# A change to a kernel

A Trainium2 kernel in raw Bass. Each change is traced through the code before it is run; then its result is given, and at the end why.

## The inputs

From the reference program:

~~~python
D_MODEL = 1024
BATCH = 1
SEQ = 1024
DEPTH = 2
N_MIXERS = 4
BLOCK = 128
CONV_K = 4
ROPE_THETA = 10000.0
EPS = 1e-6
LN_EPS = 1e-5
DEEPNORM_ALPHA = (2 * DEPTH) ** 0.25
DEEPNORM_BETA = (8 * DEPTH) ** -0.25
GDN_HEADS = 8
GDN_DK = 128
GDN_DV = 128
GDN_CHUNK = 64
GDN_QK = GDN_HEADS * GDN_DK
GDN_V = GDN_HEADS * GDN_DV
GDN_CONV = 2 * GDN_QK + GDN_V
GDN_IN = GDN_CONV + GDN_V + 2 * GDN_HEADS
SWA_HEADS = 16
SWA_KV_HEADS = 2
SWA_HD = 64
SWA_WINDOW = 128
SWA_Q = SWA_HEADS * SWA_HD
SWA_KV = SWA_KV_HEADS * SWA_HD
SWA_IN = SWA_Q + 2 * SWA_KV + SWA_Q
FOX_HEADS = 16
FOX_HD = 64
FOX_W = FOX_HEADS * FOX_HD
FOX_IN = 4 * FOX_W + FOX_HEADS
MLSTM_HEADS = 8
MLSTM_DQK = 64
MLSTM_DV = 128
MLSTM_CHUNK = 64
MLSTM_QKW = MLSTM_HEADS * MLSTM_DQK
MLSTM_V = MLSTM_HEADS * MLSTM_DV
MLSTM_IN = 2 * MLSTM_QKW + 3 * MLSTM_V + 2 * MLSTM_HEADS
kernel_name = "hybrid_interleaved_gdn_swa_fox_mlstm"
~~~

The reference program's inputs, by name, type and shape:

~~~text
x: float32 [1, 1024, 1024]
a_w_in: float32 [1, 1024, 4112]
a_conv: float32 [1, 4, 3072]
a_a_log: float32 [1, 8]
a_dt_bias: float32 [1, 8]
a_norm_g: float32 [1, 128]
a_w_out: float32 [1, 1024, 1024]
b_w_in: float32 [1, 1024, 2304]
b_sinks: float32 [1, 16]
b_w_out: float32 [1, 1024, 1024]
c_w_in: float32 [0, 1024, 4112]
c_f_bias: float32 [0, 16]
c_q_norm: float32 [0, 64]
c_k_norm: float32 [0, 64]
c_w_out: float32 [0, 1024, 1024]
d_w_in: float32 [0, 1024, 4112]
d_conv: float32 [0, 4, 1024]
d_gate_bias: float32 [0, 16]
d_norm_g: float32 [0, 128]
d_w_out: float32 [0, 1024, 1024]
ln_g: float32 [2, 1024]
ln_b: float32 [2, 1024]
~~~

## The kernel

This version passes the check below. Parts that the changes do not touch are left out, as marked.

~~~python
from contextlib import ExitStack
import numpy as np
import concourse.bass as bass
from concourse import mybir
F32 = mybir.dt.float32
F32R = mybir.dt.float32r
ALU = mybir.AluOpType
ACT = mybir.ActivationFunctionType
P = 128
SEQ = 1024
DM = 1024
NT = SEQ // P
NK = DM // P
# ... lines 14 to 18 left out
GH = 8
CONV_K = 4
QKV_TILES = 3 * GH
TILES = QKV_TILES + GH
GDN_IN = 4112
GATE_COL = 128 * TILES
QKV_GROUPS = 2 * QKV_TILES
SH = 16
HD = 64
KVH = 2
SWA_Z0 = 1280
SCALE = HD ** -0.5
UNITS = SH // 4 * NT
WR = 9
SLICES = 2 * NK
TOKEN_BANKS = (0, 1, 6, 7)
LOGIT_BANKS = ((2, 3), (1, 4))
GATE_BANK, VALUE_BANK, PROB_BANK = 0, 5, 6
PAIRS = UNITS // 2
PASSES = 3
GROUP = NK * PASSES
STEP = 3
AT_ROOTS, AT_SCALE, AT_OUT = 0.1277, 0.1535, 0.215
AT_VALUES = 0.2498
AT_TOKEN = (0.2269, 0.2663)
AT_MATRIX, AT_MATRIX_STEP = 0.2837, 0.0233
AT_BLOCKS, AT_INVERSE, AT_INVERSE_STEP = 0.4843, 0.504, 0.0197
AT_SCAN, AT_SCAN_STEP = 0.5696, 0.0238
LAST_BLOCKS, LAST_INVERSE, LAST_SCAN, LAST_SCAN_STEP = 0.2209, 0.3486, 0.4255, 0.0229
# ... lines 48 to 63 stand in the diff
    elif p == GH:
        groups = list(range(QKV_GROUPS, QKV_GROUPS + GATE_SPLIT))
    elif p == GH + 1:
        groups = list(range(QKV_GROUPS + GATE_SPLIT, 2 * TILES))
    else:
        groups = []
    last = 2 * TILES - 2
    events = []
    for i, g in enumerate(groups):
        t0 = GROUP * i
        for q in range(0, GROUP, STEP):
            events.append((t0 + q, 0, ("mm", g, q)))
        end = t0 + GROUP - 0.5
        events.append((end, 1, ("end", g, 0)))
        if g % 2 == 0 and g // 2 + 1 < TILES:
            events.append((t0 + 6.6, 1, ("weights", g // 2 + 1, 0)))
            if g // 2 + 2 < TILES:
                events.append((t0 + 15.9, 1, ("fetch", g // 2 + 2, 0)))
        if g % 2 == 0 and g // 2 + 1 < TILES:
            events.append((t0 + 6.8, 1, ("low", g // 2 + 1, 0)))
        for k in range(CONV_K if g < QKV_GROUPS else 2):
            if g < last:
                events.append((end + 0.58 + k * 6.95, 2, ("piece", g, k)))
            elif k == 0:
                events.append((end + 0.2, 2, ("piece", g, k)))
    span = GROUP * max(len(groups), 1)
    slots = []
    if 0 <= p - 3 < GH or 0 <= p - 2 < GH:
        slots += [(AT_ROOTS, ("OF", 0))]
# ... lines 93 to 99 stand in the diff
        slots += [(AT_TOKEN[i], ("T", i)) for i in range(2)]
        slots += [(AT_MATRIX + AT_MATRIX_STEP * c, ("M", c)) for c in range(NT + 1)]
    for r in (p - 3, p - 2):
        if 0 <= r < GH:
            blocks, inverse, scan, step = (AT_BLOCKS, AT_INVERSE, AT_SCAN, AT_SCAN_STEP) if r < GH - 1 else \
                                          (LAST_BLOCKS, LAST_INVERSE, LAST_SCAN, LAST_SCAN_STEP)
            items = [(blocks, ("X", 0))] + [(inverse + AT_INVERSE_STEP * i, ("L", i)) for i in range(4)]
            items += [(scan + step * (3 * c + i), ("ABC"[i], c)) for c in range(NT) for i in range(3)]
            shift = p - 2 - r
            slots += [(at - shift, (n, c, r)) for at, (n, c) in items if 0 <= at - shift < 1]
    for at, item in slots:
        events.append((at * span, 3, (item + (0,))[:3]))
    events.sort(key=lambda e: (e[0] + lag.get(e[2][0], 0.0), e[1]))
    out = [e[2] for e in events]
    if p == GH + 2:
        out += [("piece", last, 1), ("piece", last + 1, 1)]
    return out
PLANS, SCALAR_PLANS, VECTOR_PLANS = ([plan(p, lag) for p in range(GH + 3)] for lag in ({}, LAG_SCALAR, LAG_VECTOR))
class Link:
    def __init__(self, eng, sem):
        self.eng, self.sem, self.n = eng, sem, 0
# ... lines 121 to 125 left out
def hybrid_trunk(nc, x, a_w_in, a_conv, a_a_log, a_dt_bias, a_norm_g, a_w_out, b_w_in, b_sinks, b_w_out,
# ... lines 127 to 129 left out
    w_out = [a_w_out[0], b_w_out[0]]
# ... lines 131 to 134 left out
    ctx = ExitStack()
    with ctx:
        def sem(name):
            return ctx.enter_context(nc.semaphore(name))
        taken = [0]
        def sbuf(stack, name, shape, dt=F32):
            taken[0] += -(-4 * int(np.prod(shape[1:])) // 32) * 32
            return stack.enter_context(nc.sbuf_tensor(name, shape, dt))
# ... lines 143 to 147 left out
        taken[0] = 0
        st = ExitStack()
        qT, kT, k_dec, v_tok, aT, nT = [None] * 3, [None] * 3, [None] * 2, [None] * 2, [None] * 2, [None] * 2
        def ring_buffers(slots, odd):
            for i in slots:
# ... lines 153 to 180 left out
        bias2 = sbuf(st, "bias2", [P, 2, GH])
# ... lines 182 to 184 left out
        sc = {n: sbuf(st, "sc_" + n, [P, GH, NT]) for n in
# ... lines 186 to 189 left out
        spare_at = taken[0]
# ... lines 191 to 194 left out
        gt = gt_room[:, :].rearrange("p (a h c) -> p a h c", a=8, h=GH)
        st.close()
        taken[0] = 0
        st = ExitStack()
        bT = sbuf(st, "bT", [P, NK, SEQ])
        st1 = ExitStack()
# ... lines 201 to 204 left out
        after_projection = taken[0]
        raw_at = 4 * (NK + 2 * (NK - 1)) * DM + 512
        stp = ExitStack()
# ... lines 208 to 210 left out
        room = sbuf(stp, "room", [P, (spare_at - taken[0]) // 4])
# ... lines 212 to 215 left out
        stp.close()
        taken[0] = after_projection
        stz = ExitStack()
        z_hi, z_lo = [None] * 2, [None] * 2
        z_hi[1] = sbuf(stz, "z_hi1", [P, NK, P], F32R)
        z_lo[1] = sbuf(stz, "z_lo1", [P, NK, P], F32R)
        zt = sbuf(stz, "zt", [P, HALF])
        logit_near = sbuf(stz, "logit_near", [P, 2, 4, 2 * P])
        prob = sbuf(stz, "prob", [P, 2, 2, 4, P])
        sm = {n: sbuf(stz, "sm_" + n, [P, 2, 4]) for n in ("max", "neg", "sum", "off", "sink", "den", "rden")}
        room1 = sbuf(stz, "room1", [P, (raw_at - 12 * DM - taken[0]) // 4])
        zg = sbuf(stz, "zg", [P, 3, SEQ])
        z_lo[0] = sbuf(stz, "z_lo0", [P, NK, P], F32R)
        room2 = sbuf(stz, "room2", [P, (spare_at - taken[0]) // 4])
        z_raw = sbuf(stz, "z_raw", [P, NK, P])
        z_hi[0] = sbuf(stz, "z_hi0", [P, NK, P], F32R)
        logit_far = sbuf(stz, "logit_far", [P, 2, 4, 2 * P])
        logit = [(logit_far, logit_near)[u // 2][:, u % 2] for u in range(4)]
        stz.close()
        st1.close()
        st.close()
        taken[0] = 0
        st = ExitStack()
        lng = sbuf(st, "lng", [P, DM])
        lnb = sbuf(st, "lnb", [P, DM])
        xres = sbuf(st, "xres", [P, 2, DM])
# ... lines 242 to 250 stand in the diff
        third = ExitStack()
        beside = sbuf(third, "beside", [P, 96])
        wo_third = sbuf(third, "wo_third", [P, DM])
        third.close()
        taken[0] -= 4 * (96 + DM)
        ws_raw = sbuf(st, "ws_raw", [P, 2, HALF])
        gap = sbuf(st, "gap", [P, (spare_at - taken[0]) // 4])
# ... lines 258 to 265 stand in the diff
        s_small = sem("s_small")
        s_xtr = sem("s_xtr")
        s_xhi = sem("s_xhi")
        s_xlo = sem("s_xlo")
        s_ctr = sem("s_ctr")
        s_cw = sem("s_cw")
        s_wraw = sem("s_wraw")
# ... lines 273 to 278 stand in the diff
        s_ga = sem("s_ga")
        s_gc = sem("s_gc")
        s_gct = sem("s_gct")
        s_gr = sem("s_gr")
        s_gio = sem("s_gio")
        s_halo = sem("s_halo")
        s_evac = sem("s_evac")
        s_tap = sem("s_tap")
        s_th = sem("s_th")
        s_silu = sem("s_silu")
        s_zth = sem("s_zth")
        s_zt = sem("s_zt")
        s_gated = sem("s_gated")
        s_kd = sem("s_kd")
        s_dve = sem("s_dve")
        s_act = sem("s_act")
        s_tr = sem("s_tr")
        s_sq = sem("s_sq")
        s_sk = sem("s_sk")
        s_tev = sem("s_tev")
# ... lines 299 to 316 left out
        s_ks = sem("s_ks")
        s_qs = sem("s_qs")
        s_resid = sem("s_resid")
        s_oq = sem("s_oq")
        s_y = sem("s_y")
        s_vnew = sem("s_vnew")
        s_su = sem("s_su")
        s_av = sem("s_av")
        s_state = sem("s_state")
        s_o = sem("s_o")
        s_sso = sem("s_sso")
        s_of = sem("s_of")
        s_fs = sem("s_fs")
        s_oscaled = sem("s_oscaled")
        s_ot = sem("s_ot")
        s_otev = sem("s_otev")
        L = []
        for i in range(2):
            L.append({n: sem(f"l{i}_{n}") for n in
                      ("ohi", "olo", "wohi", "wolo", "y", "params", "yev", "st", "sqrt", "dve", "ln",
# ... lines 337 to 343 stand in the diff
        q_kvhi = sem("q_kvhi")
        q_kvlo = sem("q_kvlo")
        q_slice = sem("q_slice")
        q_raw = [sem(f"q_raw{i}") for i in range(2)]
        q_hi = sem("q_hi")
        q_lo = sem("q_lo")
        q_group = sem("q_group")
        q_rope = sem("q_rope")
        q_dve = sem("q_dve")
        q_tr = sem("q_tr")
        q_tev = sem("q_tev")
        z_rawd = sem("z_rawd")
        z_his = sem("z_his")
        z_los = sem("z_los")
        z_group = sem("z_group")
        z_th = sem("z_th")
        z_t = sem("z_t")
        s_s = sem("s_s")
        s_logit = sem("s_logit")
        z_slice = sem("z_slice")
# ... lines 364 to 371 left out
        s_bg = sem("s_bg")
# ... lines 373 to 383 left out
        def channel_tile(w):
            return (w % 3) * GH + w // 3 if w < QKV_TILES else w
        @block.sync
        def _(sp):
# ... lines 388 to 392 left out
            for i, buf in enumerate((qT[0], kT[0], qT[1])):
                sp.dma_start(buf[0:CONV_K, :], a_conv[0][:, DM * i:DM * (i + 1)]).then_inc(s_small, 16)
# ... lines 395 to 399 left out
            gc_broadcast(0)
            for h in range(GH):
                sp.wait_ge(s_m, NT * (h + 1))
                for b in range(4):
                    sp.dma_start(blocks_in[h % 2].rearrange("(c b) j i -> b j c i", b=4)[b],
                                 nT[h % 2][32 * b:32 * b + 32, :, 32 * b:32 * b + 32]).then_inc(s_pin, 16)
                if h + 1 < GH:
                    gc_broadcast(h + 1)
                sp.wait_ge(s_pin, 64 * (h + 1))
                sp.dma_start(blocks[:, :, :], blocks_in[h % 2]).then_inc(s_pb, 16)
                sp.wait_ge(s_inv, h + 1)
                sp.dma_start(blocks_out[h % 2], blocks[:, :, :]).then_inc(s_pout, 16)
                sp.wait_ge(s_pout, 16 * (h + 1))
                if h:
                    sp.wait_ge(s_y, NT * h)
                else:
                    sp.wait_ge(s_const, 10)
                for b in range(4):
                    sp.dma_start(xT[32 * b:32 * b + 32, :, 32 * b:32 * b + 32],
                                 blocks_out[h % 2].rearrange("(c b) j i -> b j c i", b=4)[b]).then_inc(s_xt, 16)
# ... lines 420 to 436 stand in the diff
                for t in range(NT):
                    if i == 0:
                        if t >= 2:
                            sp.wait_ge(s["yev"], 2 * (t - 1))
                        sp.dma_start(xres[:, t % 2, :], x[0, t * P:(t + 1) * P, :]).then_inc(s["x"][t % 2], 16)
                        if t == 3 or t == NT - 1:
                            b = t // 4
                            if b:
                                sp.wait_ge(q_kvlo, 1)
                            else:
                                sp.wait_ge(s_gated, 2 * GH)
                            sp.dma_start(kv_raw[:, :, :], wb_tiles[:, 4 * b:4 * b + 4, DM:DM + 2 * P])\
                              .then_inc(q_kvraw, 16)
                    else:
                        sp.wait_ge(s["ln"], t + 1)
                        sp.dma_start(out[0, t * P:(t + 1) * P, :], yr[:, t % 2, :]).then_inc(s["o"][t % 2], 16)
            out_stage(0)
            sp.wait_ge(L[0]["y"], NT)
            sp.dma_start(cosr[:, :, :], rope_cos.rearrange("(t p) d -> p t d", p=P)).then_inc(q_small, 16)
            sp.dma_start(sinr[:, :, :], rope_sin.rearrange("(t p) d -> p t d", p=P)).then_inc(q_small, 16)
# ... lines 457 to 470 left out
            for j in range(2):
                sp.wait_ge(L[1]["o"][j], 16 * NT // 2)
        @block.gpsimd
        def _(pool):
# ... lines 475 to 492 left out
            for h in range(GH):
                if h + 1 < GH:
# ... lines 495 to 506 left out
            pool.wait_ge(L[0]["xlo"], 2 * NT)
# ... lines 508 to 519 left out
            def low_gate(j):
# ... lines 521 to 525 left out
                pool.tensor_tensor(z_lo[j % 2][:, :, :], z_raw[:, :, :], z_hi[j % 2][:, :, :].bitcast(F32),
                                   ALU.subtract).then_inc(z_los, 1)
            def apply_gate(j):
                pool.wait_ge(s_ob, NT // 2 * (j // 2 + 1))
                pool.wait_ge(z_t, 2 * (j + 1))
                pool.tensor_tensor(bT[:, j, :], zg[:, (j + 1) % 3, :], bT[:, j, :], ALU.mult).then_inc(s_bg, 1)
            low_gate(0)
            low_gate(1)
            low_gate(2)
            for j in range(0, NK, 2):
                apply_gate(j)
                apply_gate(j + 1)
                for m in (j + 3, j + 4):
                    if m < NK:
                        low_gate(m)
        @block.tensor
        def _(pe):
            pe.wait_ge(s_const, 6)
            def project(g, q):
                w, b = g // 2, g % 2
                if q == 0:
                    pe.wait_ge(s_whi, w + 2)
                    pe.wait_ge(s_wlo, w + 2)
                    if g >= 0:
                        bank_free(pe, g - 2)
                for i in range(q, q + STEP):
                    k, j = i // PASSES, i % PASSES
                    lhs = (w_hi, w_hi, w_lo)[j][w % 2]
# ... lines 554 to 559 stand in the diff
                pe.wait_ge(s_x[t], 16)
                for b in range(2):
                    n = 2 * t + b
                    if n >= 4:
                        pe.wait_ge(s_xlo, n - 3)
                    for k in range(4):
                        mm = pe.transpose(ps[:, 4 + n % 4, k * P:(k + 1) * P],
                                          tok[:, t, (4 * b + k) * P:(4 * b + k + 1) * P], ident[:, :])
                    mm.then_inc(s_xtr, 1)
            for t in range(NT):
                turn_input(t)
            pe.wait_ge(s_xlo, NT)
            for q in range(0, GROUP, STEP):
                project(-2, q)
            pe.wait_ge(s_small, 96)
            for w in range(QKV_TILES):
                buf = (qT[0], kT[0], qT[1])[w // 8]
                mm = pe.transpose(ps[:, 2, CONV_K * w:CONV_K * (w + 1)], buf[0:CONV_K, (w % 8) * P:(w % 8 + 1) * P],
                                  ident[0:CONV_K, 0:CONV_K])
            mm.then_inc(s_ctr, 1)
            pe.wait_ge(s_xlo, 2 * NT)
# ... lines 581 to 631 left out
            def level(h, i):
                n = nT[h % 2]
                if i == 0:
                    pe.wait_ge(s_xr, h + 1)
                    pe.wait_ge(s_m, NT * min(h + 2, GH))
# ... lines 637 to 664 left out
            def with_state(h, c):
# ... lines 666 to 669 left out
                pe.wait_ge(s_o, NT * h + c)
# ... lines 671 to 685 left out
            def update(h, c):
                pe.wait_ge(s_vnew, NT * h + c + 1)
                if c == 0 and h >= 1:
                    pe.wait_ge(s_o, NT * h)
                if c < NT - 1:
                    pe.matmul(ps[:, 4, 0:P], k_dec[h % 2][:, c, :], v_new[:, :], start=True, stop=True)\
                      .then_inc(s_su, 1)
                pe.matmul(ps[:, 2, P:2 * P], aT[h % 2][:, c, :], v_new[:, :], start=True, stop=True)\
                  .then_inc(s_av, 1)
            def transpose_out(h):
                pe.wait_ge(s_oscaled, h + 1)
                pe.wait_ge(s_m, NT * min(h + 2, GH))
                for b in range(2):
                    for c in range(4):
                        mm = pe.transpose(ps[:, 5 + b, c * P:(c + 1) * P], o_tok[:, 4 * b + c, :], ident[:, :])
                    mm.then_inc(s_ot, 1)
            def out_step(i, t, k):
                for half in range(2):
                    for j in range(PASSES):
                        lhs = (act_hi, act_hi, act_lo)[j]
                        rhs = (wo_hi, wo_lo, wo_hi)[j][k]
                        mm = pe.matmul(ps[:, OUT_BANKS[t] + half, :], lhs[:, k, t * P:(t + 1) * P],
                                       rhs[:, HALF * half:HALF * (half + 1)],
                                       start=(k == 0 and j == 0), stop=(k == NK - 1 and j == PASSES - 1))
                if k == NK - 1:
                    mm.then_inc(L[i]["y"], 1)
            def out_pair(i, k):
# ... lines 713 to 720 stand in the diff
                out_step(i, 1, k)
            for p, events in enumerate(PLANS):
# ... lines 723 to 730 stand in the diff
                        transpose_out(p - 3)
                    elif kind == "M" and a < NT:
                        scores(p - 1, a)
                    elif kind == "L":
                        level(b, a)
                    elif kind == "A":
                        with_state(b, a)
                    elif kind == "B":
                        solve(b, a)
                    elif kind == "C":
                        update(b, a)
            def project_step(n, k):
                bl, t = n // NT, n % NT
                w = (2 * P, HALF, HALF)[bl]
                sl = ((bl - 1) * NK + k) % WR
                hi, lo = (kv_hi[:, k, :], kv_lo[:, k, :]) if bl == 0 else (ws_hi[:, sl, :], ws_lo[:, sl, :])
                if k == 0:
                    if n < 2:
                        pe.wait_ge(L[0]["yev"], 2 * NT)
                        pe.wait_ge(q_kvlo, 2)
                    if bl == 0:
                        pe.wait_ge(L[0]["xlo"], 2 * max(t + 1, NT - 1 if n >= 2 else 0))
# ... lines 753 to 756 left out
                for j in range(PASSES):
                    lhs = (act_hi, act_hi, act_lo)[j]
                    rhs = (hi, lo, hi)[j]
                    mm = pe.matmul(ps[:, TOKEN_BANKS[n % 4], 0:w], lhs[:, k, t * P:(t + 1) * P], rhs,
                                   start=(k == 0 and j == 0), stop=(k == NK - 1 and j == PASSES - 1))
                return mm
            def project_tokens(n):
                for k in range(NK):
                    mm = project_step(n, k)
                mm.then_inc(q_group, 1)
            def out_stage(i):
                s = L[i]
                def turn(t):
                    pe.wait_ge(s["ln"], t + 1)
                    for b in range(2):
                        n = 2 * t + b
                        if n >= 4:
                            pe.wait_ge(s["xlo"], n - 3)
                        elif n >= 2:
                            pe.wait_ge(s["yev"], 6)
                        for k in range(4):
                            mm = pe.transpose(ps[:, 4 + (n + 2) % 4, k * P:(k + 1) * P],
# ... lines 779 to 785 stand in the diff
                        pe.wait_ge(s["yev"], 2 * (before[t] + 1))
                    for k in range(NK):
                        out_step(i, t, k)
                    if i == 0:
                        for u in ((0,), (1,), (2, 3), (4,), (5,), (6,))[t - 2]:
                            turn(u)
                if i == 0:
                    project_tokens(0)
                    project_tokens(1)
                    turn(NT - 1)
            out_stage(0)
            def turn_tokens(n):
                pe.wait_ge(q_rope, n + 1)
                if n >= 2:
                    pe.wait_ge(q_tev, n - 1)
                for c in range(2 if n < NT else 4):
                    mm = pe.transpose(ps[:, 2 + n % 2, c * P:(c + 1) * P], qr[:, n % 2, c * P:(c + 1) * P], ident[:, :])
                mm.then_inc(q_tr, 1)
            last = 2 * NT - 1
            for n in range(2, 3 * NT):
# ... lines 806 to 830 left out
            def project_gate(g, third):
                j, b = g // 2, g % 2
                if third == 0:
                    pe.wait_ge(z_los, j + 1)
                    if g:
                        pe.wait_ge(z_t, g)
                for i in range(8 * third, 8 * third + 8):
                    k, q = i // PASSES, i % PASSES
# ... lines 839 to 844 left out
                    elif g == PAIRS - 1 and q == PASSES - 1:
# ... lines 846 to 871 left out
            for k in range(PAIRS):
# ... lines 873 to 879 left out
                if k + 2 < PAIRS:
# ... lines 881 to 884 left out
        def _(act):
# ... lines 886 to 894 left out
            def high(w):
                act.wait_ge(s_wraw, 16 * (w + 2))
                if w >= 1:
                    act.wait_ge(s_group, 2 * w)
                act.activation(w_hi[w % 2][:, :, :], w_raw[:, :, :], ACT.Copy).then_inc(s_whi, 1)
# ... lines 900 to 902 left out
            for n in range(2 * NT):
                act.wait_ge(s_xtr, n + 1)
                t, b = n // 2, n % 2
                act.activation(act_hi[:, 4 * b:4 * b + 4, t * P:(t + 1) * P],
                               ps[:, 4 + n % 4, :].rearrange("p (k q) -> p k q", k=4), ACT.Copy).then_inc(s_xhi, 1)
# ... lines 908 to 911 left out
            for b in range(2):
                act.wait_ge(s_group, b + 1)
                act.activation(gates[:, HALF * b:HALF * (b + 1)], ps[0:16, b, :], ACT.Copy).then_inc(s_gev, 1)
# ... lines 915 to 925 left out
            def evacuate(g):
                b = g % 2
                act.wait_ge(s_group, g + 3)
# ... lines 929 to 938 left out
                if b:
                    act.wait_ge(s_evac, g)
                    act.activation(xs[:, 1, 0:CONV_K - 1], xs[:, 0, HALF:HALF + CONV_K - 1], ACT.Copy)\
# ... lines 942 to 947 left out
                act.activation(conv[b], ps[:, b, :], ACT.Copy, scale=convw[:, CONV_K - 1, tile:tile + 1])
                act.activation(xs[:, b, CONV_K - 1:], ps[:, b, :], ACT.Copy).then_inc(s_evac, 1)
# ... lines 950 to 954 left out
            def token_major(h, i):
                act.wait_ge(s_tr, 2 * h + i + 1)
                if h >= 2:
                    act.wait_ge(s_av, NT * (h - 1))
                act.activation(v_tok[h % 2][:, 4 * i:4 * i + 4, :],
                               ps[:, 5, :].rearrange("p (c q) -> p c q", c=4), ACT.Copy).then_inc(s_tev, 1)
                for bank, slot, out_sum, done in ((7, 1, "ssk", s_sk), (6, 0, "ssq", s_sq)):
                    if bank == 7:
                        act.wait_ge(s_kd, 2 * h + i + 1)
                    for q in range(4):
                        c = 4 * i + q
                        if NT * h + c:
                            act.wait_ge(done, NT * h + c)
                        act.activation(sq_junk[:, slot, :], ps[:, bank, q * P:(q + 1) * P], ACT.Square,
                                       accum_out=sc[out_sum][:, h, c:c + 1]).then_inc(done, 1)
            def squares(h, c):
                act.wait_ge(s_o, NT * h + c + 1)
                if NT * h + c >= 2:
                    act.wait_ge(s_sso, NT * h + c - 1)
                act.activation(sso_junk[:, c % 2, :], o_tok[:, c, :], ACT.Square, accum_out=sc["sso"][:, h, c:c + 1])\
# ... lines 975 to 981 stand in the diff
                    if k == NK - 1:
                        act.wait_ge(z_group, 2 * NK)
# ... lines 984 to 1001 stand in the diff
                    elif kind == "piece" and a < QKV_GROUPS and b == CONV_K - 2:
                        gate_tanh(a)
                    elif kind == "weights":
                        high(a)
                    elif kind == "fetch":
                        fetch(a)
                    elif kind == "T":
                        token_major(h, a)
                    elif kind == "OF":
                        if o >= 0:
                            act.wait_ge(s_of, o + 1)
                            act.activation(sc["sso"][:, o, :], sc["sso"][:, o, :], ACT.Sqrt).then_inc(s_fs, 1)
                        if o + 1 < GH:
                            act.wait_ge(s_ak, o + 2)
                            act.activation(sc["rk"][:, o + 1, :], sc["rk"][:, o + 1, :], ACT.Sqrt).then_inc(s_rk, 1)
                    elif kind == "OT":
                        for q in range(2):
                            act.wait_ge(s_ot, 2 * o + q + 1)
                            act.activation(tok[:, o, HALF * q:HALF * (q + 1)], ps[:, 5 + q, :], ACT.Copy)\
                               .then_inc(s_otev, 1)
                    elif kind == "M":
# ... lines 1023 to 1027 left out
                    elif kind == "L" and a == 0:
                        act.wait_ge(s_lv, 4 * r + 1)
                        src = ps[:, 6, 0:256].rearrange("p (c j) -> p c j", c=NT)
                        act.activation(uT[32:64, :, 0:32], src[32:64], ACT.Copy)
                        act.activation(uT[96:128, :, 0:32], src[96:128], ACT.Copy).then_inc(s_ut, 1)
                    elif kind == "L" and a == 2:
                        act.wait_ge(s_lv, 4 * r + 3)
                        act.activation(uT[64:128, :, :], ps[64:128, 6, :].rearrange("p (c j) -> p c j", c=NT),
                                       ACT.Copy).then_inc(s_ut, 1)
                    elif kind == "A" and a >= 1:
                        act.wait_ge(s_qs, 7 * r + a)
                        act.activation(q_state[:, :], ps[:, 3, 0:P], ACT.Copy, scale=sc["exp"][:, r, a:a + 1])\
                           .then_inc(s_oq, 1)
                        squares(r, a - 1)
                    elif kind == "B":
                        act.wait_ge(s_y, NT * r + a + 1)
                        act.activation(v_new[:, :], ps[:, 3, P:2 * P], ACT.Copy, scale=sc["cj"][:, r, a:a + 1])\
                           .then_inc(s_vnew, 1)
                    elif kind == "C" and a == NT - 1:
                        squares(r, a)
            def out_stage(i):
                s = L[i]
                for k in range(NK):
                    if k >= EARLY_OUT[i]:
                        high_out(i, k)
                    if k >= EARLY[i]:
                        high_wo(i, k)
                def high_x(t):
                    for b in range(2):
                        n = 2 * t + b
                        act.wait_ge(s["xtr"], n + 1)
                        act.activation(act_hi[:, 4 * b:4 * b + 4, t * P:(t + 1) * P],
                                       ps[:, 4 + (n + 2) % 4, :].rearrange("p (k q) -> p k q", k=4), ACT.Copy)\
                           .then_inc(s["xhi"], 1)
                for t in range(NT):
                    if i == 0 and t in (5, 7):
                        b = t // 2 - 2
                        act.wait_ge(q_kvraw, 16 * (b + 1))
                        act.activation(kv_hi[:, 4 * b:4 * b + 4, :], kv_raw[:, :, :], ACT.Copy).then_inc(q_kvhi, 1)
# ... lines 1067 to 1073 left out
            def high_gate(j):
# ... lines 1075 to 1077 left out
                act.activation(z_hi[j % 2][:, :, :], z_raw[:, :, :], ACT.Copy).then_inc(z_his, 1)
            def high_slice(n):
# ... lines 1080 to 1082 left out
                act.activation(ws_hi[:, n % WR, :], ws_raw[:, n % 2, :], ACT.Copy).then_inc(q_hi, 1)
            for n in range(3 * NT):
# ... lines 1085 to 1090 left out
                if bl == 0:
                    act.activation(kd[:, :, (t + 1) * P:(t + 2) * P],
                                   ps[:, 2 + n % 2, 0:256].rearrange("p (a q) -> p a q", a=2), ACT.Copy)\
                       .then_inc(q_tev, 1)
                else:
                    act.activation(bT[:, 4 * (bl - 1):4 * bl, t * P:(t + 1) * P],
                                   ps[:, 2 + n % 2, :].rearrange("p (a q) -> p a q", a=4), ACT.Copy)\
# ... lines 1098 to 1106 left out
            def probs(u):
                for w, done in ((0, s_pe0), (1, s_pe1)):
# ... lines 1109 to 1111 left out
                    act.activation(prob[:, u % 2, w], ps[:, PROB_BANK + w, :].rearrange("p (i q) -> p i q", i=4), ACT.Copy)\
# ... lines 1113 to 1115 left out
            for k in range(PAIRS):
                if k % 2 == 0 and k // 2 + 1 < NK:
                    high_gate(k // 2 + 1)
                if k + 1 < PAIRS:
# ... lines 1120 to 1124 left out
                if k + 1 < PAIRS:
# ... lines 1126 to 1131 left out
                if k:
                    act.wait_ge(z_t, k)
# ... lines 1134 to 1137 left out
        def _(dve):
            own = Link(dve, s_dve)
            def low(w):
                dve.wait_ge(s_whi, w + 2)
                dve.tensor_tensor(w_lo[w % 2][:, :, :], w_raw[:, :, :], w_hi[w % 2][:, :, :].bitcast(F32),
                                  ALU.subtract).then_inc(s_wlo, 1)
            low(-1)
            for n in range(2 * NT):
# ... lines 1146 to 1148 left out
                dve.tensor_tensor(act_lo[cut], ps[:, 4 + n % 4, :].rearrange("p (k q) -> p k q", k=4),
                                  act_hi[cut].bitcast(F32), ALU.subtract).then_inc(s_xlo, 1)
# ... lines 1151 to 1157 left out
            own.next(dve.tensor_tensor(gt[:, 1], lg[:, GH:2 * GH, :],
                                       bias2[:, 0, :].unsqueeze(2).broadcast_to([P, GH, NT]), ALU.add))
            dve.tensor_scalar(gt[:, 0], lg[:, 0:GH, :], -1.0, 80.0, ALU.mult, ALU.min).then_inc(s_gd, 1)
# ... lines 1161 to 1168 left out
            dve.scalar_tensor_tensor(sc["g"][:, :, :], gt[:, 2], -1.0,
                                     bias2[:, 1, :].unsqueeze(2).broadcast_to([P, GH, NT]), ALU.mult, ALU.mult)\
# ... lines 1171 to 1173 left out
            gcp = ps[:, 3, 128:192].rearrange("p (h c) -> p h c", h=GH)
            glp = ps[:, 3, 192:256].rearrange("p (h c) -> p h c", h=GH)
# ... lines 1176 to 1178 left out
            dve.tensor_tensor(gt[:, 1], gt[:, 0], sc["gc"][:, :, :], ALU.subtract).then_inc(s_gd, 1)
# ... lines 1180 to 1185 left out
            def piece(g, k):
                w, b = g // 2, g % 2
                if g >= QKV_GROUPS:
                    zacc = xs[:, b, CONV_K - 1:]
                    z = g - QKV_GROUPS
                    if k == 0:
                        dve.wait_ge(s_zth, z + 1)
                        dve.wait_ge(s_tap, QKV_GROUPS)
                        if z >= 2:
                            dve.wait_ge(s_gated, z - 1)
                        dve.scalar_tensor_tensor(zacc, th[:, :], 1.0, ps[:, b, :], ALU.add, ALU.mult).then_inc(s_zt, 1)
                    else:
# ... lines 1198 to 1200 left out
                        dve.scalar_tensor_tensor(dst, zacc, norm_g[:, 0:1], dst, ALU.mult, ALU.mult)\
                           .then_inc(s_gated, 1)
# ... lines 1203 to 1234 left out
                dve.wait_ge(s_ak, h + 1)
                own.next(dve.tensor_scalar(sc["ssk"][:, h, :], sc["ssk"][:, h, :], EPS, None, ALU.add))
                own.wait()
                own.next(dve.reciprocal(sc["ssk"][:, h, :], sc["ssk"][:, h, :]))
                own.wait()
                own.next(dve.tensor_tensor(sc["cj"][:, h, :], sc["ssk"][:, h, :], sc["beta"][:, h, :], ALU.mult))
                own.wait()
                own.next(dve.tensor_scalar(sc["ncj"][:, h, :], sc["cj"][:, h, :], -1.0, None, ALU.mult))
            def matrices(h, c):
                dve.wait_ge(s_dt, NT * h + c + 1)
                dve.wait_ge(s_kk, NT * h + c + 1)
                bank = 5 + c % 3
                if c == 0:
                    own.wait()
                own.next(dve.scalar_tensor_tensor(nT[h % 2][:, c, :], ps[:, bank, 0:P], sc["ncj"][:, h, c:c + 1],
                                                  decay[:, c, :], ALU.mult, ALU.mult))
                dve.tensor_tensor(aT[h % 2][:, c, :], ps[:, bank, P:2 * P], decay[:, c, :], ALU.mult)\
                   .then_inc(s_m, 1)
            def low_out(i, k):
                dve.wait_ge(L[i]["ohi"], k + 1)
                dve.tensor_tensor(act_lo[:, k, :], (tok, bT)[i][:, k, :], act_hi[:, k, :].bitcast(F32), ALU.subtract)\
# ... lines 1256 to 1271 stand in the diff
                    elif kind == "low":
                        low(a)
                    elif kind == "OF":
                        if o >= 0:
                            dve.wait_ge(s_sso, NT * (o + 1))
                            dve.scalar_tensor_tensor(sc["sso"][:, o, :], sc["sso"][:, o, :], 1.0 / P,
                                                     sc["aq"][:, o, :], ALU.mult, ALU.add).then_inc(s_of, 1)
                    elif kind == "T":
                        dve.wait_ge(s_tr, 2 * h + a + 1)
                        if h >= 2:
                            dve.wait_ge(s_av, NT * (h - 1))
                        dve.tensor_tensor(k_dec[h % 2][:, 4 * a:4 * a + 4, :],
                                          ps[:, 7, :].rearrange("p (c q) -> p c q", c=4),
                                          sc["kdec"][:, h, 4 * a:4 * a + 4].unsqueeze(2).broadcast_to([P, 4, P]),
                                          ALU.mult).then_inc(s_kd, 1)
                    elif kind == "VS":
                        v = p - 2
                        dve.wait_ge(s_rk, v + 1)
                        dve.tensor_tensor(v_tok[v % 2][:, :, :], v_tok[v % 2][:, :, :],
                                          sc["rk"][:, v, :].unsqueeze(2).broadcast_to([P, NT, P]), ALU.mult)\
# ... lines 1292 to 1299 left out
                    elif kind == "M":
# ... lines 1301 to 1316 left out
                    elif kind == "L" and a == 1:
# ... lines 1318 to 1322 left out
                    elif kind == "L" and a == 3:
# ... lines 1324 to 1326 left out
                    elif kind == "A" and a >= 1:
# ... lines 1328 to 1332 left out
                    elif kind == "C":
# ... lines 1334 to 1341 left out
                        dve.wait_ge(s_av, NT * r + a + 1)
                        if a == 0:
                            dve.tensor_copy(o_tok[:, 0, :], ps[:, 2, P:2 * P]).then_inc(s_o, 1)
                        else:
                            dve.wait_ge(s_oq, 7 * r + a)
                            dve.tensor_tensor(o_tok[:, a, :], ps[:, 2, P:2 * P], q_state[:, :], ALU.add)\
                               .then_inc(s_o, 1)
            def out_stage(i):
                s = L[i]
                own = Link(dve, s["dve"])
                for k in range(NK):
                    if k >= EARLY_OUT[i]:
                        low_out(i, k)
                    if k >= EARLY[i]:
                        low_wo(i, k)
                def low_x(t):
                    for b in range(2):
# ... lines 1359 to 1361 left out
                        dve.tensor_tensor(act_lo[cut], ps[:, 4 + (n + 2) % 4, :].rearrange("p (k q) -> p k q", k=4),
                                          act_hi[cut].bitcast(F32), ALU.subtract).then_inc(s["xlo"], 1)
                dve.wait_ge(s["params"], 32)
                for t in range(NT):
                    if i == 0 and t in (5, 7):
                        b = t // 2 - 2
                        dve.wait_ge(q_kvhi, b + 1)
                        dve.wait_ge(s["wolo"], NK)
                        dve.tensor_tensor(kv_lo[:, 4 * b:4 * b + 4, :], kv_raw[:, :, :],
                                          kv_hi[:, 4 * b:4 * b + 4, :].bitcast(F32), ALU.subtract).then_inc(q_kvlo, 1)
# ... lines 1372 to 1390 left out
                    dve.tensor_scalar(mv[:, q, 2:3], mv[:, q, 1:2], LN_EPS, None, ALU.add).then_inc(s["st"], 1)
# ... lines 1392 to 1394 left out
                    own.next(dve.tensor_scalar(yr[:, q, :], yr[:, q, :], mv[:, q, 0:1], mv[:, q, 3:4],
                                               ALU.subtract, ALU.mult))
# ... lines 1397 to 1407 left out
            def low_slice(n):
                dve.wait_ge(q_hi, n + 1)
                dve.tensor_tensor(ws_lo[:, n % WR, :], ws_raw[:, n % 2, :], ws_hi[:, n % WR, :].bitcast(F32),
                                  ALU.subtract).then_inc(q_lo, 1)
# ... lines 1412 to 1444 left out
            def biased(u):
# ... lines 1446 to 1466 left out
                dve.tensor_tensor(sm["off"][:, q, :], sinks[:, 4 * jj:4 * jj + 4], sm["max"][:, q, :],
                                  ALU.subtract).then_inc(s_neg, 1)
# ... lines 1469 to 1490 left out
            def gate(g):
# ... lines 1492 to 1495 left out
                dve.scalar_tensor_tensor(zg[:, (j + 1) % 3, HALF * b:HALF * (b + 1)], zt[:, :], 1.0, ps[:, GATE_BANK, :],
                                         ALU.add, ALU.mult).then_inc(z_t, 1)
# ... lines 1498 to 1501 left out
            for k in range(PAIRS):
                if k + 1 < PAIRS:
# ... lines 1504 to 1512 left out
                if k + 1 < PAIRS:
# ... lines 1514 to 1526 left out
def kernel(**inputs):
# ... lines 1528 to 1533 left out
    for name, a in named:
        arrays[f"in_{name}"] = a
        args.append(nc.dram_tensor(f"in_{name}", a.shape, mybir.dt.from_np(a.dtype), kind="ExternalInput").ap())
    args.append(nc.dram_tensor("out_0", (1, SEQ, DM), F32, kind="ExternalOutput").ap())
# ... lines 1538 to 1540 left out
~~~

## The check

Each version is built for the chip and then run in the instruction-level simulator with its race detector on. The run must end, and the outputs must be finite and agree with the reference within bounds. A version can fail by a data race, a semaphore race, a deadlock, NaN or inf, wrong values, a read of memory that it has not written, or a refusal by the build. The simulator fills memory that was never written with NaN and refuses most reads of bytes that still belong to an earlier tile. The race detector takes semaphore waits and drains, with what follows from them, as order. Queue order serves between TensorE's matmuls and transposes, except in the row-tile case below; on another engine it does not order a compute instruction's write after an earlier compute instruction's read, whatever the distance. It also counts as data races, when nothing orders them, two engines on one PSUM bank and 32-partition quadrant, reads included; two matmuls from different row tiles of one tiling mode into one bank and quadrant; and two Pool instructions in which different Q7 cores both read or both write the same 16 partitions, the cores being counted from each operand's start partition. A wait on an engine's compute instruction covers its earlier compute instructions. Most reads of SBUF or PSUM bytes last written under another tensor's name are refused, padding included.

## Change 1, to the kernel above

~~~diff
--- before.py
+++ after.py
@@ -48,16 +48,18 @@
 GATE_FROM = 18
 GATE_SPLIT = 10
 OUT_BANKS = (0, 2, 4, 0, 2, 0, 2, 0)
-EARLY, EARLY_OUT = (3, 1), (3, 3)
-OUT_RING = (2, 3)
+EARLY, EARLY_OUT = (5, 1), (5, 3)
+OUT_SLOT = ((0, 1, 2, 0, 1, 0, 1, 3), (0, 1, 2, 0, 1, 2, 0, 1))
+def last_use(i, k):
+    return max(m for m in range(k) if OUT_SLOT[i][m] == OUT_SLOT[i][k])
 def slices_before(n, refill):
     if n < 2:
         return (2 * n, 2 * n + 1)
     if n < WR - 2:
         return (n + 2,)
     return range(WR, SLICES) if n == refill else ()
-LAG_SCALAR = {"end": 1.7, "piece": 5.5, "A": 1.6, "B": 0.3, "M": 3.0, "T": 0.6, "L": 6.3}
-LAG_VECTOR = {"piece": 0.9, "A": 0.1, "C": 0, "M": 0.8, "T": 1.9, "L": 7.5}
+LAG_SCALAR = {"WO": 1.5, "WW": 0.0, "OT": 2.0, "end": 1.7, "piece": 5.5, "A": 1.6, "B": 0.3, "M": 3.0, "T": 0.6, "L": 6.3}
+LAG_VECTOR = {"WO": 5.0, "WW": 4.0, "piece": 0.9, "A": 0.1, "C": 0, "M": 0.8, "T": 1.9, "L": 7.5}
 def plan(p, lag):
     if p < GH:
         groups = list(range(6 * p, 6 * p + 6))
@@ -93,7 +95,12 @@
     if 0 <= p - 3 < GH:
         slots += [(AT_SCALE, ("OS", 0)), (AT_OUT, ("OT", 0))]
     if p == GH + 2:
-        slots += [(0.1 + 0.2 * k, ("W", k)) for k in range(EARLY[0])]
+        slots += [(0.02 + 0.02 * k, ("W", k)) for k in range(2)]
+        for k in range(3, EARLY[0]):
+            slots += [(0.14 + 0.02 * k, ("WW", k)), (0.145 + 0.02 * k, ("WO", k))]
+    if p == GH + 1:
+        events += [(t0 + 5.0 + 3 * k, 3, ("WO", k, 0)) for k in range(3)]
+        events += [(t0 - 16.0 + 9 * k, 3, ("WW", k, 0)) for k in range(3)]
     if 0 <= p - 2 < GH:
         slots += [(AT_VALUES, ("VS", 0))]
     if 0 <= p - 1 < GH:
@@ -242,9 +249,18 @@
         yr = sbuf(st, "yr", [P, 2, DM])
         kv_hi = sbuf(st, "kv_hi", [P, NK, 2 * P], F32R)
         wo_hi, wo_lo = [None] * NK, [None] * NK
-        for k in range(1, NK):
+        for k in range(1, 5):
             wo_hi[k] = sbuf(st, f"wo_hi{k}", [P, DM], F32R)
-        for k in range(1, NK):
+        early = ExitStack()
+        wo_early = sbuf(early, "wo_early", [P, DM])
+        early.close()
+        taken[0] -= 4 * DM
+        wo_hi[5] = sbuf(st, "wo_hi5", [P, DM], F32R)
+        for k in range(1, 3):
+            wo_lo[k] = sbuf(st, f"wo_lo{k}", [P, DM], F32R)
+        for k in range(6, NK):
+            wo_hi[k] = sbuf(st, f"wo_hi{k}", [P, DM], F32R)
+        for k in range(3, NK):
             wo_lo[k] = sbuf(st, f"wo_lo{k}", [P, DM], F32R)
         stats = sbuf(st, "stats", [P, 2, 2, 6])
         mv = sbuf(st, "mv", [P, 2, 4])
@@ -258,8 +274,8 @@
         wo_raw = sbuf(st, "wo_raw", [P, 2, DM])
         wo_hi[0] = sbuf(st, "wo_hi0", [P, DM], F32R)
         wo_lo[0] = sbuf(st, "wo_lo0", [P, DM], F32R)
-        out_raw = [[wo_raw[:, 0, :], wo_raw[:, 1, :]] for _ in range(2)]
-        out_raw[1].append(wo_third[:, :])
+        out_raw = [[wo_raw[:, 0, :], wo_raw[:, 1, :], wo_early[:, :], wo_third[:, :]],
+                   [wo_raw[:, 0, :], wo_raw[:, 1, :], wo_third[:, :]]]
         st.close()
         s_const = sem("s_const")
         s_x = [sem(f"s_x{t}") for t in range(NT)]
@@ -273,6 +289,7 @@
         s_whi = sem("s_whi")
         s_wlo = sem("s_wlo")
         s_group = sem("s_group")
+        s_slice = sem("s_slice")
         s_gev = sem("s_gev")
         s_gtr = sem("s_gtr")
         s_gd = sem("s_gd")
@@ -337,7 +354,7 @@
                        "xtr", "xhi", "xlo")})
             L[i]["x"] = [sem(f"l{i}_x{j}") for j in range(2)]
             L[i]["o"] = [sem(f"l{i}_o{j}") for j in range(2)]
-            L[i]["wr"] = [sem(f"l{i}_wr{j}") for j in range(OUT_RING[i])]
+            L[i]["wr"] = [sem(f"l{i}_wr{j}") for j in range(max(OUT_SLOT[i]) + 1)]
         q_c = sem("q_const")
         q_small = sem("q_small")
         q_kvraw = sem("q_kvraw")
@@ -420,17 +437,19 @@
             def out_stage(i):
                 s = L[i]
                 for k in range(NK):
-                    if i == 0 and k < 2:
+                    if i == 0 and k < 3:
                         sp.wait_ge(s_tr, 2 * GH)
                         sp.wait_ge(s_av, NT * (GH - 1))
                     if i == 1 and k == 0:
                         sp.wait_ge(z_los, NK)
                     if i == 1 and k == 1:
                         sp.wait_ge(z_group, 2 * (NK - 1))
-                    if k >= OUT_RING[i]:
-                        sp.wait_ge(s["wolo"], k - OUT_RING[i] + 1)
-                    sp.dma_start(out_raw[i][k % OUT_RING[i]], w_out[i][k * P:(k + 1) * P, :])\
-                      .then_inc(s["wr"][k % OUT_RING[i]], 16)
+                    j = OUT_SLOT[i][k]
+                    if j in OUT_SLOT[i][:k]:
+                        sp.wait_ge(s["wolo"], last_use(i, k) + 1)
+                    elif i == 0 and j == 3:
+                        sp.wait_ge(s_gated, 2 * GH)
+                    sp.dma_start(out_raw[i][j], w_out[i][k * P:(k + 1) * P, :]).then_inc(s["wr"][j], 16)
                 sp.wait_ge(s["olo"], NK)
                 sp.dma_start(lng[:, :], ln_g[i].partition_broadcast(P)).then_inc(s["params"], 16)
                 sp.dma_start(lnb[:, :], ln_b[i].partition_broadcast(P)).then_inc(s["params"], 16)
@@ -554,6 +573,8 @@
                     rhs = (act_hi, act_lo, act_hi)[j]
                     mm = pe.matmul(ps[:, g % 2, :], lhs[:, k, :], rhs[:, k, HALF * b:HALF * (b + 1)],
                                    start=(i == 0), stop=(i == GROUP - 1))
+                    if g == 2 * TILES - 1 and j == PASSES - 1 and k < NK - 1:
+                        mm.then_inc(s_slice, 1)
                 if q + STEP == GROUP:
                     mm.then_inc(s_group, 1)
             def turn_input(t):
@@ -713,8 +734,11 @@
                 pe.wait_ge(L[i]["olo"], k + 1)
                 pe.wait_ge(L[i]["wolo"], k + 1)
                 if i == 0 and k == 0:
+                    pe.wait_ge(s_o, NT * GH)
+                    out_step(0, 1, 0)
                     pe.wait_ge(s_zt, 2 * GH)
-                    pe.wait_ge(s_o, NT * GH)
+                    out_step(0, 0, 0)
+                    return
                 if i == 1 and k == 0:
                     pe.wait_ge(z_t, PAIRS)
                 out_step(i, 0, k)
@@ -723,8 +747,8 @@
                 for kind, a, b in events:
                     if kind == "mm" and a > 0:
                         project(a, b)
-                    elif kind == "W" and a == 0:
-                        out_pair(0, 0)
+                    elif kind == "W":
+                        out_pair(0, a)
                     elif kind == "T":
                         token_major(p - 1, a)
                     elif kind == "OT":
@@ -779,7 +803,7 @@
                                               tok[:, t, (4 * b + k) * P:(4 * b + k + 1) * P], ident[:, :])
                         mm.then_inc(s["xtr"], 1)
                 before = (None, None, None, 0, 1, 3, 4, 5)
-                for k in range(1 - i, NK):
+                for k in range((2, 0)[i], NK):
                     out_pair(i, k)
                 for t in range(2, NT):
                     if before[t] is not None:
@@ -975,7 +999,10 @@
                    .then_inc(s_sso, 1)
             def high_out(i, k):
                 if i == 0:
-                    act.wait_ge(s_group, 2 * TILES + 2)
+                    if k < NK - 1:
+                        act.wait_ge(s_slice, k + 1)
+                    else:
+                        act.wait_ge(s_group, 2 * TILES + 2)
                     act.wait_ge(s_gated, 2 * (k + 1))
                 else:
                     act.wait_ge(z_slice, min(k + 1, NK - 1))
@@ -984,18 +1011,19 @@
                     act.wait_ge(s_bg, k + 1)
                 act.activation(act_hi[:, k, :], (tok, bT)[i][:, k, :], ACT.Copy).then_inc(L[i]["ohi"], 1)
             def high_wo(i, k):
-                act.wait_ge(L[i]["wr"][k % OUT_RING[i]], 16 * (k // OUT_RING[i] + 1))
-                if k == 1 and i == 0:
-                    act.wait_ge(s_av, NT * GH)
-                elif k == 1:
+                act.wait_ge(L[i]["wr"][OUT_SLOT[i][k]], 16 * OUT_SLOT[i][:k + 1].count(OUT_SLOT[i][k]))
+                if k == 6 and i == 0:
+                    act.wait_ge(s_group, 2 * TILES + 2)
+                elif k == 1 and i == 1:
                     act.wait_ge(s_pv, UNITS)
-                act.activation(wo_hi[k][:, :], out_raw[i][k % OUT_RING[i]], ACT.Copy).then_inc(L[i]["wohi"], 1)
+                act.activation(wo_hi[k][:, :], out_raw[i][OUT_SLOT[i][k]], ACT.Copy).then_inc(L[i]["wohi"], 1)
             for p, events in enumerate(SCALAR_PLANS):
                 h, o = p - 1, p - 3
                 for kind, a, b in events:
                     r = b
-                    if kind == "W":
+                    if kind == "WO":
                         high_out(0, a)
+                    elif kind == "WW":
                         high_wo(0, a)
                     if kind == "end":
                         evacuate(a)
@@ -1256,16 +1284,21 @@
                    .then_inc(L[i]["olo"], 1)
             def low_wo(i, k):
                 dve.wait_ge(L[i]["wohi"], k + 1)
+                if i == 0 and k in (2, 3):
+                    dve.wait_ge(s_group, 2 * TILES + 2 * (k - 2))
+                elif i == 1 and k == 1:
+                    dve.wait_ge(z_t, PAIRS)
                 if k >= NK - 2:
                     dve.wait_ge((s_gated, s_bg)[i], (2 * GH, NK)[i])
-                dve.tensor_tensor(wo_lo[k][:, :], out_raw[i][k % OUT_RING[i]], wo_hi[k][:, :].bitcast(F32), ALU.subtract)\
+                dve.tensor_tensor(wo_lo[k][:, :], out_raw[i][OUT_SLOT[i][k]], wo_hi[k][:, :].bitcast(F32), ALU.subtract)\
                    .then_inc(L[i]["wolo"], 1)
             for p, events in enumerate(VECTOR_PLANS):
                 h, o = p - 1, p - 3
                 for kind, a, b in events:
                     r = b
-                    if kind == "W":
+                    if kind == "WO":
                         low_out(0, a)
+                    elif kind == "WW":
                         low_wo(0, a)
                     if kind == "piece":
                         piece(a, b)
~~~

### Trace

1. The hunks, in order.
- Constants: `EARLY[0]` and `EARLY_OUT[0]` go from 3 to 5. `OUT_SLOT` and `last_use` replace `OUT_RING`. The lag tables gain "WO", "WW" and "OT".
- `plan`: p=10 has W 0 and 1, then WW/WO for 3 and 4. p=9 has WO/WW for 0 to 2.
- SBUF: `wo_early` shares bytes with `wo_hi[5]`; `wo_lo[1..2]` move before `wo_hi[6..7]`.
- `out_raw[0]` gets four buffers. `s_slice` is new, and `wr` is sized by slot.
- sp `out_stage`: new slot waits.
- PE: `s_slice` increments; `out_pair(0,0)` is split; early pairs are 0 and 1, and the stage starts at 2.
- act: `high_out` waits on `s_slice`; the waits of `high_wo` change.
- DVE: `low_wo` waits on `s_group` or `z_t`; the WO/WW events are split.

2. Plan counts. At p=9 the groups are 58..63 (QKV_GROUPS=48, TILES=32), and after the loop t0 = 24*5 = 120. WW falls at 104, 113, 122 and WO at 125, 128, 131. On act WO shifts to 126.5, 129.5, 132.5. On DVE WW is at 108, 117, 126 and WO at 130, 133, 136. At p=10 the span is 24, with WW 3, 4 at 4.8, 5.28 and WO 3, 4 at 4.92, 5.4 plus lag. Is any k done twice or never? The early ones are k=0..4 for both halves, and the stages take `k >= EARLY_OUT[0]` = 5 and `k >= EARLY[0]` = 5. Each k occurs once, in order. PE does 0 and 1 early, then `range((2, 0)[i], NK)`. That closes.

3. DMA slots for i=0 are (0,1,2,0,1,0,1,3). k=3 waits `wolo` 1, k=4 waits 2, k=5 waits `last_use`+1 = 4, k=6 waits 5, and k=7 waits `s_gated` 16. `high_wo` waits 16*count: k=0 16, k=3 32, k=5 48 on slot 0; k=1, 4, 6 give 16, 32, 48 on slot 1; k=2 and k=7 give 16. Can two transfers share a semaphore in flight, the case the Trainium skill's DMA page warns of? Each reuse follows the `wolo` of the slot's previous user, which had waited for that DMA's full count. No. For i=1, `last_use(1,k)+1` = k-2, the old value.

4. Byte layout. lng, lnb, xres, yr and kv_hi end at 32768. `wo_hi1..4` end at 49152; `wo_early`/`wo_hi5` are 49152..53248; `wo_lo1` is 53248..57344; `wo_lo2` ends at 61440; `wo_hi6,7` end at 69632; `wo_lo3..7` end at 90112, as before. The total is unchanged, so `gap` keeps its size. With stats and mv the offset is 90240, and plus 384 `wo_third` begins at 90624.

5. Can `wo_hi[5]` overwrite `wo_early` while k=2 is being read? `high_wo(0,5)` waits `wr[0]` 48. That DMA waited `wolo` 4, and `wolo` 4 follows `low_wo(0,2)`, which follows the act read of `wo_early`. Each name is written before its own reads. Closed by `sp.wait_ge(s["wolo"], last_use(i, k) + 1)`.

6. Early overwrite of `act_hi`. PE group 63 does k slice by slice and increments `s_slice` at j=2 for k=0..6. Groups 62 and 63 read the two token halves; 63 comes last, so `s_slice >= k+1` means every read of slice k is over (matmuls complete in order, the Trainium skill's TensorE page says). Slice 7 waits `s_group` 66, which is g=63. `act_lo` slice k is written after `ohi`, hence after the j=1 read. No mm gets two increments, since k=7 is excluded from `s_slice`. `tok[:,k]` is final at `s_gated` 2(k+1).

7. PE `out_pair(0,0)`: `s_o` 64, then banks 2, 3; `s_zt` 16, then banks 0, 1. Could act still be reading bank 3? Its last printed read is the one giving `s_vnew`, which PE waited for before the last `aT` matmul, and DVE then read bank 2 before `s_o` 64. Banks 2 and 3 are free. Banks 0 and 1 were read for gates 62 and 63 before `s_zt` 16. `transpose_out(7)` uses 5 and 6. Each bank gets one start at k=0, so the open groups do not clear each other.

8. Deadlock at p=9? act at 104 needs DMA 0. sp issues it after `s_inv` 8, `s_y` 56, `s_tr` 16 and `s_av` 56. Head 7's levels lie at 0.3486..0.408 of 144, about 50..59 plus lag, and head 6's scan ended at 0.117. `high_out(0,0)` at 126.5 needs group 63's first slice. PE reaches it once `bank_free` sees gate 61, whose first piece is near 97 on DVE. DVE's `low_out` at 130 follows. W 1 needs `wolo` 2 and `olo` 2, both produced at p=9. No cycle.

9. Deadlock at p=10? act order: OF, OS, WW3, WW4, WO3, WO4, OT. DVE order: OF, OS, WW3, WW4, WO3, WO4, final pieces. WO4 needs `s_gated` 10, from z=9 (g=57), in p=8. The final pieces need OT from act, which waits for nothing later than itself. PE W 0 needs `s_zt` 16, whose pieces are in p=9. DMA 7 waits the final pieces and is used only in `out_stage`. It closes.

10. Bytes written while head 7 is still running: `wo_hi0..2`, `wo_lo0..2`, `wo_raw`, `wo_early`. The old `s_av` 64 wait on `wo_hi1` is gone, so `s_av` 56 and `s_tr` 16 stand behind the DMAs, meaning head 6 is finished. Head 7 uses slot 1 of both the three-slot and the two-slot rings. 32768..57344 holds exactly six 4096-byte buffers, the size of six freed ring buffers. `wo_lo2` waits `s_group` 64 (g=61, last user of weight slot 0), while `wo_lo3` and `wo_hi6` wait 66. That fits weight buffers from 57344 on, though the ring and weight allocations are left out, so these overlaps cannot be confirmed. The same holds for `wo_hi0`/`wo_lo0` past `spare_at`. `wo_hi3` and later come after act's `squares(7,7)`, which waits `s_o` 64.

11. `wo_third` for i=0: its DMA waits `s_gated` 16, the end of DVE's recurrent phase. Could a later DMA into `ws_raw` hit it? sp waits `L[0]["y"]` and pool waits `L[0]["xlo"]`. Both follow PE's `wolo` 8 wait. `kv_raw` at t=3 follows `yev` 4, likewise after `wolo` 8. Safe.

12. i=1 with the moved buffers. `wo_lo1`, `wo_lo2` now come from DVE over former `wo_hi6,7` bytes, where `z_lo1` or `zt` may lie. `low_wo(1,1)` waits `z_t` 16, after PE's last gate matmul and DVE's last `zt` read. `wo_hi6` on act comes after DMA 6, which waits `wolo` 4, hence also after `z_t` 16. All gates precede the stage on DVE, so nothing blocks.

13. Weighing. Counts, slot reuse, banks and both plans hold. The riskiest new access is act's early write of `act_hi` during group 63, closed by `act.wait_ge(s_slice, k + 1)`. What remains open is a possible race in the unseen layout at p=9, against which the added waits look well placed. The forecast is that the check passes.

Verdict before the run: it passes the check (chance of passing: 75 in 100).

### Result

The version passed the check.

## Why change 1 passed

A near version failed with a data race:

~~~text
RaceCondition: Single-core race (core 0)
WRITE(wo_lo1) without proper synchronization with prior op READ(zt) which is DVE instruction #1541, but this WRITE is only synchronized with DVE instructions through #1537.
Prior Instruction I-13134 : DVE TensorScalarPtr wait:S[s_bg]>=5 out=[dt.float32@zg_set+2560:[[3072, 128], [1, 512]]] in=[dt.float32@zt_set:[[512, 128], [1, 512]], 1, dt.float32@ps_set:[[4096, 128], [1, 512]]] op0=AluOpType.add reverse0=False op1=AluOpType.mult reverse1=False apply_transpose=False is_tensor_scalar_addr=False is_scalar_tensor_tensor=True is_tensor_tensor_scan=False negate_second_output=False  update:S[z_t]++1
[cut]
~~~

From that version to this one:

~~~diff
--- before.py
+++ after.py
@@ -1287,4 +1287,6 @@
                 if i == 0 and k in (2, 3):
                     dve.wait_ge(s_group, 2 * TILES + 2 * (k - 2))
+                elif i == 1 and k == 1:
+                    dve.wait_ge(z_t, PAIRS)
                 if k >= NK - 2:
                     dve.wait_ge((s_gated, s_bg)[i], (2 * GH, NK)[i])
~~~

The place that could most easily break is stage 1's `wo_lo[1]`. Moving it ahead of `wo_hi[6]` puts it on bytes 53248 to 57344. `wo_hi[6]` held these before, written by the scalar engine. Now the vector engine writes them itself, at k = 1, over bytes where `zt` lay.

The near version's message names the pair: WRITE(`wo_lo1`) against READ(`zt`) in DVE instruction #1541, with order shown only through #1537. The reader waits `s_bg` >= 5 and writes `zg_set+2560`. If that offset counts elements it is zg slot 2, second half, which with that wait is likely gate g = 15, the last one. It carries the sixteenth increment of `z_t`.

The one differing line, `dve.wait_ge(z_t, PAIRS)` under `elif i == 1 and k == 1`, waits for those 16, so the read is finished before the write. The deciding rule comes from the check: queue order on a non-TensorE engine does not order a compute instruction's write after an earlier compute instruction's read.

In the earlier kernel, stage 1's `wo_hi[6]` followed a DMA that waited `wolo` 4. That vector increment comes after the last gate, and a wait on an engine's compute instruction covers its earlier compute instructions.

On a chip. No chip run of this version is shown, and a pass in the simulator leaves that open.

The trace in hindsight. Step 12 decided it: it saw that `wo_lo1` takes over the old `wo_hi6` bytes and that `zt` may lie there, and closed it with `z_t` 16, after "DVE's last `zt` read". The message now confirms the overlap, which was left open because `after_projection` is set by left-out lines. Step 10's overlaps with the ring and weight buffers rested on left-out allocations, and step 8 on the unseen body of `bank_free`; the pass settles both for the simulator. Step 13 named `act_hi` as the riskiest access, whereas the near run shows a race at `wo_lo1`; no run tests the kernel without the `s_slice` wait.

To carry over. When a buffer move lets a compute instruction of an engine other than TensorE write bytes that an earlier compute instruction of the same engine read under another name, look for a semaphore wait covering that last read, because the check does not accept queue order there.
